# A change to a kernel

A Trainium2 kernel in Tile for eight cores. Each change is traced through the code before it is run; then its result is given, and at the end why.

## The inputs

From the reference program:

~~~python
D_MODEL = 1024
BATCH = 1
SEQ = 256
DEPTH = 2
N_MIXERS = 2
EPS = 1e-6
NSA_HEADS = 16
NSA_KV_GROUPS = 4
NSA_HEAD_DIM = 64
NSA_Q_DIM = NSA_HEADS * NSA_HEAD_DIM
NSA_KV_DIM = NSA_KV_GROUPS * NSA_HEAD_DIM
NSA_IN_COLS = NSA_Q_DIM + 6 * NSA_KV_DIM + 3 * NSA_HEADS
CMP_BLOCK = 32
CMP_STRIDE = 16
CMP_HIDDEN = 256
SEL_BLOCK = 64
SEL_TOP_N = 16
WINDOW = 512
Q_BLOCK = 128
SEL_Q_CHUNK = 16
REL_BUCKETS = 32
REL_MAX_DIST = 128
SSD_EXPAND = 2
SSD_D_INNER = SSD_EXPAND * D_MODEL
SSD_HEAD_DIM = 64
SSD_HEADS = SSD_D_INNER // SSD_HEAD_DIM
SSD_GROUPS = 8
SSD_STATE = 128
SSD_CONV = 4
SSD_CHUNK = 128
SSD_CONV_DIM = SSD_D_INNER + 2 * SSD_GROUPS * SSD_STATE
SSD_IN_COLS = SSD_D_INNER + SSD_CONV_DIM + SSD_HEADS
DT_MIN = 1e-3
DT_MAX = 1e-1
MLP_HIDDEN = 4 * D_MODEL
N_NSA_LAYERS = (DEPTH + 1) // 2
N_SSD_LAYERS = DEPTH // 2
kernel_name = 'nsa_mamba2_interleaved_trunk'
~~~

## The kernel

This version passes the check below. Parts that the changes do not touch are left out, as marked.

~~~python
import math
import ml_dtypes
import numpy as np
import concourse.bass as bass
from concourse import mybir
ALL = ("core_a", "core_b", "hbm")
BF = mybir.dt.bfloat16
F32 = mybir.dt.float32
FR = mybir.dt.float32r
ACT = mybir.ActivationFunctionType
OP = mybir.AluOpType
AX = mybir.AxisListType
ENG = mybir.EngineType
GROUPS = [list(range(8))]
EPS = 1e-6
NEG = -1e30
def input_shard_spec():
    return {
        "nsa_w_out": (None, None, ALL),
        "ssd_w_out": (None, None, ALL),
        "mlp_w_up": (None, None, ALL),
        "mlp_w_down": (None, None, ALL),
    }
def _bucket(dist):
    d = np.maximum(dist, 0)
    df = np.maximum(d, 1).astype(np.float32)
    large = 16 + (np.log(df / np.float32(16)) / np.float32(math.log(8.0)) * np.float32(16)).astype(np.int32)
    large = np.minimum(large, 31)
    return np.where(d < 16, d, large)
C_ID, C_M31, C_NID, C_U, C_ONE, C_U2, C_L, C_END = 0, 128, 130, 258, 386, 514, 642, 770
# ... lines 31 to 43 left out
def _onehot():
    c = np.zeros((33, 512), np.float32)
    dist = 255 - np.arange(512)
    bk = np.where(dist >= 0, _bucket(dist), 32)
    c[bk, np.arange(512)] = 1.0
    return c.astype(ml_dtypes.bfloat16)
def kernel(tc, ins, outs):
    nc = tc.nc
    with tc.sbuf_pool(name="sb", bufs=1) as sb, tc.psum_pool(name="ps", bufs=8) as psp:
        with tc.manual_schedule(engines={ENG.PE, ENG.Activation, ENG.DVE, ENG.SP}):
            rx = {}
            for n, w in (("o", 128), ("x1", 128), ("h10", 130), ("h11", 128), ("h12", 128), ("h13", 128), ("x2", 128), ("t2", 1), ("y", 256), ("x3", 128),
                         ("h30", 130), ("h31", 128), ("h32", 128), ("h33", 128), ("x4", 128)):
                for a in range(2):
                    rx[n, a] = sb.tile([128, 8, w], F32 if w == 1 else BF, name=f"rx_{n}{a}", tag=f"rx_{n}{a}")
            with tc.collective(replica_groups=GROUPS, shared_outs=[t[:] for t in rx.values()], sems=len(rx)) as cc:
                _body(tc, nc, ins, outs[0], sb, psp, cc, rx)
def _body(tc, nc, ins, out, sb, psp, cc, rcv):
    V, S, G, PE, DQ = nc.vector, nc.scalar, nc.gpsimd, nc.tensor, nc.sync
    H = range(2)
    def T(name, shape, dt=BF, tag=None):
        return sb.tile(shape, dt, name=name, tag=tag or name)
    def bank(dt=F32):
        return psp.tile([128, 512 if dt == F32 else 1024], dt, name="bk", tag="bk")
    def mm(o, l, r, st, sp):
        PE.matmul(o, lhsT=l, rhs=r, start=st, stop=sp)
    def coll(dst, src, **kw):
        recv = sems.pop(0)
        n = cc.remote_dma_broadcast_einops(dst, src, remote_sem=recv, **kw)
        cc.wait_inc(recv, n, acquire=[dst])
    def ag(dst, src):
        coll(dst, src, repeat="R p f -> S p R f")
    sems = list(cc.sems)
    S.preload_act_table_set("natural_log_exp_and_others")
    pid = DQ.partition_id()
    gidx = pid // 2
    pidg = G.partition_id()
    cst = nc.inline_tensor(_consts(), name="kconst")
    ohc = nc.inline_tensor(_onehot(), name="kbucket")
    cb = T("cb", [128, C_END])
    x_sb = T("x_sb", [128, 2, 1024])
    xr = ins["x"][0].rearrange("(a p) f -> p a f", p=128)
    nrm = T("nrm", [32, 128])
    S.dma_start(out=x_sb[:, 0], in_=xr[:, 0])
    S.dma_start(out=cb[:, 0:C_NID], in_=cst[:, 0:C_NID])
    S.dma_start(out=nrm[0:16, :], in_=ins["norm_mix_w"].rearrange("l (c d) -> (l c) d", d=128))
    S.dma_start(out=nrm[16:32, :], in_=ins["norm_mlp_w"].rearrange("l (c d) -> (l c) d", d=128))
    window, width = [], [3]
    small = []
    def later(o, i):
        small.append((o, i))
    def bulk(o, i):
        d = DQ.dma_start(out=o, in_=i)
        if len(window) >= width[0]:
            tc.add_manual_dep(d.ins, window[-width[0]], mybir.DependencyInfo(
                mybir.DependencyClass.Sync, mybir.DependencyReason.DATA), reason="bulk load window")
        window.append(d.ins.name)
        if small and width[0] == 3:
            o, i = small.pop(0)
            DQ.dma_start(out=o, in_=i)
    w_in = T("w_in", [128, 8, 512])
    wi = ins["nsa_w_in"][0].rearrange("(c p) n -> p c n", p=128)
    DQ.dma_start(out=w_in[:, :, 0:128], in_=wi[:, :, bass.ds(pid * 128, 128)])
    tab = T("tab", [33, 2])
    G.memset(tab[32:33, :], NEG)
    DQ.dma_start(out=tab[0:32, :], in_=ins["rel_table"][:, bass.ds(pid * 2, 2)])
    oh = T("oh", [33, 512])
    DQ.dma_start(out=oh[:], in_=ohc[:, :])
    def load_kv(j, i, f=bulk):
        f(w_in[:, :, 128 + 64 * j:192 + 64 * j], wi[:, :, bass.ds(gidx * 64 + (1024 + 256 * i), 64)])
    load_kv(0, 2, DQ.dma_start)
    load_kv(1, 4, DQ.dma_start)
    DQ.dma_start(out=x_sb[:, 1], in_=xr[:, 1])
    load_kv(2, 0)
    load_kv(3, 1)
    DQ.dma_start(out=cb[:, C_NID:C_U], in_=cst[:, C_NID:C_U])
    w1 = T("w1", [128, 32, 256])
    for q in range(4):
        for j, n in enumerate(("cmp_w1_k", "cmp_w1_v")):
            bulk(w1[64 * j:64 * j + 64, 8 * q:8 * q + 8], ins[n][0, 8 * q:8 * q + 8].rearrange("l d e -> d l e"))
    w2 = T("w2", [128, 2, 2, 64])
    load_kv(4, 3)
    DQ.dma_start(out=w2[:, 0], in_=ins["cmp_w2_k"][0].rearrange("(a p) d -> p a d", p=128))
    DQ.dma_start(out=w2[:, 1], in_=ins["cmp_w2_v"][0].rearrange("(a p) d -> p a d", p=128))
    load_kv(5, 5)
    DQ.dma_start(out=cb[:, C_U:C_END], in_=cst[:, C_U:C_END])
    w_o = T("w_o", [128, 8, 128])
    wor = ins["nsa_w_out"][0].rearrange("(r p) n -> p r n", p=128)
    xo_sb = T("xo_sb", [128, 2, 128])
    def load_up(l, up):
        u = ins["mlp_w_up"][l].rearrange("(c p) n -> p c n", p=128)
        for q in range(4):
            bulk(up[:, 2 * q:2 * q + 2], u[:, 2 * q:2 * q + 2])
    def load_dn(l, dn):
        d = ins["mlp_w_down"][l].rearrange("(r p m) n -> p r m n", p=128, m=4)
        for q in range(4):
            bulk(dn[q // 2][:, 2 * (q % 2):2 * (q % 2) + 2], d[:, 2 * q:2 * q + 2])
    pg = T("pg", [34, 128])
    for i in H:
        src = ins["nsa_k_gain" if i else "nsa_q_gain"]
        G.dma_start(out=pg[32 + i:33 + i, :].rearrange("p (r d) -> p r d", r=2),
                    in_=src[0:1, :].unsqueeze(1).to_broadcast([1, 2, 64]))
    G.dma_start(out=pg[0:32, 0:64], in_=ins["cmp_pe_k"][0])
    G.dma_start(out=pg[0:32, 64:128], in_=ins["cmp_pe_v"][0])
    wg48 = T("wg48", [128, 8, 48])
    G.dma_start(out=wg48[:], in_=wi[:, :, 2560:2608])
    ident = cb[:, C_ID:C_ID + 128]
    nident = cb[:, C_NID:C_NID + 128]
    ones = cb[:, C_ONE:C_ONE + 128]
    onec = cb[:, C_ONE:C_ONE + 1]
    U = cb[:, C_U:C_U + 128]
    wrm = T("wrm", [128, 128])
    V.memset(wrm[:], 0.0)
    epst = T("epst", [128, 1], F32)
    V.memset(epst[:], EPS)
    def warm(n, w=512):
        b = bank()
        for _ in range(n):
            mm(b[:, 0:w].rearrange("p (n k) -> p n k", k=128), wrm[:],
               wrm[:].unsqueeze(1).to_broadcast([128, w // 128, 128]), True, True)
    qz = T("qz", [128, 2, 256], FR)
    kk = T("kk", [128, 2, 256], FR)
    kcT = T("kcT", [128, 128], FR)
    va = T("va", [128, 2, 2, 65])
    V.memset(qz[:].bitcast(F32), 0.0)
    V.memset(kcT[:].bitcast(F32), 0.0)
    V.memset(va[:, :, :, 64:65], 1.0)
    vca = T("vca", [16, 65])
    V.memset(vca[:, 64:65], 1.0)
    pre = T("pre", [128, 4, 260])
    V.memset(pre[:, :, 0:4], 0.0)
    warm(7)
    idf = T("idf", [128, 128], F32)
    idr = T("idr", [128, 128], FR)
    xps = {}
    def xtrans(a):
        for q in H:
            b = xps[a, q] = bank(BF)
            for c in range(4):
                PE.transpose(b[:, c * 128:(c + 1) * 128], x_sb[:, a, (4 * q + c) * 128:(4 * q + c + 1) * 128], ident)
    xT = [[T(f"x{'hl'[q]}{a}", [128, 4, 128], FR) for q in H] for a in H]
    wfq = T("wfq", [128, 8, 256], FR)
    wfc = T("wfc", [128, 8, 128], FR)
    wfv = T("wfv", [128, 8, 134], FR)
    ssq = T("ssq", [128, 2], F32)
    ms = T("ms", [128, 2], F32)
# ... lines 190 to 194 left out
    def xevac(a, q, eng):
        o = xT[a][q][:].rearrange("p c t -> p (c t)")
        if eng is S:
            S.copy(o, xps[a, q][:, 0:512])
        else:
            V.tensor_copy(o, xps[a, q][:, 0:512])
    def fold_in(eng, o, lo, hi):
        eng.tensor_tensor(o, w_in[:, :, lo:hi], nw[:, 0:8].unsqueeze(2).to_broadcast([128, 8, hi - lo]), OP.mult)
    def xsq(a):
        S.activation(junk[:], x_sb[:, a, :], ACT.Square, accum_out=ssq[:, a:a + 1])
    def xstat(a):
        s = slice(a, a + 1)
        V.tensor_scalar(ms[:, s], ssq[:, s], 1.0 / 1024, EPS, OP.mult, OP.add)
        V.tensor_scalar(ems[:, s], ms[:, s], EPS, None, OP.mult)
        S.activation(lnm[:, s], ms[:, s], ACT.Ln)
        S.activation(rx[:, s], lnm[:, s], ACT.Exp, scale=-0.5)
        S.activation(nrx[:, s], rx[:, s], ACT.Copy, scale=-1.0)
    nw = T("nw", [128, 32], F32)
    peg = T("peg", [128, 34], F32)
    gq = T("gq", [128, 1], F32)
    gk = peg[:, 33:34]
    def norm_cols():
        b = bank(BF)
        PE.transpose(b[:, 0:32], nrm[:], ident[0:32, 0:32])
        V.tensor_copy(nw[:], b[:, 0:32])
    def gain_cols():
        b = bank(BF)
        PE.transpose(b[:, 0:34], pg[:], ident[0:34, 0:34])
        V.tensor_copy(peg[:], b[:, 0:34])
        V.tensor_scalar(gq[:], b[:, 32:33], 0.125, None, OP.mult)
    skew = nc.dram_tensor("skew", [2 * 128 * 512], BF)
    Tb = T("Tb", [128, 2, 400])
    tabb = T("tabb", [33, 2, 128])
    vrow = T("vrow", [128, 2, 512])
    def toeplitz():
        for h in H:
            b = bank()
            mm(b[:], tabb[:, h, :], oh[:], True, True)
            S.copy(vrow[:, h, :], b[:])
        G.dma_start(out=skew[:].rearrange("(h p i) -> p h i", h=2, p=128), in_=vrow[:])
    def toeplitz_read():
        for h in H:
            o = h * 128 * 512 + 127
            G.dma_start(out=Tb[:, h, :], in_=skew[o:o + 128 * 511].rearrange("(p i) -> p i", i=511)[:, 0:400])
    pbk, pbc, pbv = [None, None], [None, None], [None, None]
    qb = [bank(), bank()]
    def proj(o, a, w):
        for c in range(8):
            mm(o, xT[a][c // 4][:, c % 4], w(c), c == 0, c == 7)
    def proj_qk(a):
        proj(qb[a][:, 0:256], a, lambda c: wfq[:, c, :])
    def proj_c(a):
        pbc[a] = bank()
        proj(pbc[a][:, 0:128], a, lambda c: wfc[:, c, :])
    def proj_v(a):
        pbv[a] = bank()
        proj(pbv[a][:, 0:134], a, lambda c: wfv[:, c, :])
    def fold_g():
        G.tensor_tensor(wfv[:, :, 128:134].rearrange("p c (i h) -> p c i h", i=3),
                        wg48[:].rearrange("p c (i h) -> p c i h", i=3)[:, :, :, bass.ds(pidg * 2, 2)],
                        nw[:, 0:8].unsqueeze(2).unsqueeze(3).to_broadcast([128, 8, 3, 2]), OP.mult)
# ... lines 256 to 258 left out
    qn = T("qn", [128, 2, 2, 64], F32)
    kn = T("kn", [128, 2, 2, 2, 64], F32)
# ... lines 261 to 265 left out
    def norm_rows(a):
        ps = qb[a][:, 0:256]
        S.activation(sq[:, a], ps, ACT.Square)
        V.tensor_reduce(s4[:, a], sq[:, a].rearrange("p (g d) -> p g d", d=64), AX.X, OP.add)
        S.activation(r4[:, a], s4[:, a], ACT.Ln, scale=1.0 / 64, bias=ems[:, a:a + 1])
        S.activation(r4[:, a], r4[:, a], ACT.Exp, scale=-0.5)
        V.tensor_tensor(qn[:, a], ps[:, 0:128].rearrange("p (g d) -> p g d", d=64),
                        r4[:, a, 0:2].unsqueeze(2).to_broadcast([128, 2, 64]), OP.mult)
        for br in H:
            V.tensor_scalar(kn[:, a, br], ps[:, 128 + 64 * br:192 + 64 * br].unsqueeze(1).to_broadcast([128, 2, 64]),
                            r4[:, a, 2 + br:3 + br], None, OP.mult)
    def trans_q(a):
        ta = slice(a * 128, (a + 1) * 128)
        tb = bank()
        PE.transpose(tb[:, 0:128], qn[:, a].rearrange("p h d -> p (h d)"), idf[:])
        for h in H:
            hp = slice(64 * h, 64 * h + 64)
            S.activation(qz[hp, h, ta], tb[hp, 0:128], ACT.Copy, scale=gq[hp])
    def kc_rows(a):
        S.activation(kcv[:, a, :], pbc[a][:, 0:128], ACT.Copy, scale=rx[:, a:a + 1])
    def kc_cols(a):
        ta = slice(a * 128, (a + 1) * 128)
        tb = bank()
        PE.transpose(tb[:, 0:128], kcv[:, a, :], idf[:])
        t3 = tb[:, 0:128].rearrange("p (n l) -> p n l", l=16)
        V.tensor_tensor(kcA[:, ta].rearrange("p (n l) -> p n l", l=16), t3,
                        peg[:, 0:16].unsqueeze(1).to_broadcast([128, 8, 16]), OP.add)
        V.tensor_tensor(kcB[:, ta].rearrange("p (n l) -> p n l", l=16), t3,
                        peg[:, 16:32].unsqueeze(1).to_broadcast([128, 8, 16]), OP.add)
    def val_rows(a):
        S.activation(va[:, a, :, 0:64], pbv[a][:, 0:128].rearrange("p (b d) -> p b d", d=64), ACT.Copy,
                     scale=rx[:, a:a + 1])
    def key_cols(a):
        ta = slice(a * 128, (a + 1) * 128)
        tb = bank()
        PE.transpose(tb[:, 0:128], kn[:, a, 0].rearrange("p h d -> p (h d)"), idf[:])
        PE.transpose(tb[:, 128:256], kn[:, a, 1].rearrange("p h d -> p (h d)"), idf[:])
        V.tensor_scalar(kk[:, :, ta], tb[:, 0:256].rearrange("p (j t) -> p j t", t=128), gk, None, OP.mult)
    def gates(a):
        S.activation(ge[:, a, :], pbv[a][:, 128:134], ACT.Exp, scale=nrx[:, a:a + 1])
        V.tensor_scalar(ge[:, a, :], ge[:, a, :], 1.0, None, OP.add)
        V.reciprocal(gate[:, a, :], ge[:, a, :])
        if a == 0:
            V.tensor_scalar(gate[:, 0, 0:2], gate[:, 0, 0:2], cb[:, C_M31:C_M31 + 1], None, OP.mult)
# ... lines 310 to 313 left out
    def scores_mm(a):
        n = 128 * (a + 1)
        if a == 0:
            sS[0, 0] = bank()
        for h in H:
            b = sS[0, 0] if a == 0 else bank()
            o = (b[:, h * 256:(h + 1) * 256] if a == 0 else b[:]).rearrange("p (b k) -> p b k", b=2)
            sS[a, h, "v"] = o
            mm(o, qz[:, h, a * 128:(a + 1) * 128], kk[:, :, 0:n], True, False)
            mm(o, ident, Tb[:, h:h + 1, 128 - 128 * a:256].to_broadcast([128, 2, n]), False, True)
    def scores_max(a):
        if a == 0:
            V.tensor_reduce(mx[:, a].rearrange("p h b -> p (h b)"), sS[0, 0][:].rearrange("p (b k) -> p b k", b=4),
                            AX.X, OP.max)
        else:
            for h in H:
                V.tensor_reduce(mx[:, a, h, :], sS[a, h, "v"], AX.X, OP.max)
        V.tensor_copy(mxb[:, a], mx[:, a])
    sT = {}
    def scoresT(a):
        ta = slice(a * 128, (a + 1) * 128)
        for kb in range(a + 1):
            b = sT[a, kb] = bank()
            o4 = b[:].rearrange("p (h b t) -> p h b t", h=2, b=2)
            for br in H:
                mm(o4[:, :, br, :], kk[:, br, kb * 128:(kb + 1) * 128], qz[:, :, ta], br == 0, False)
            off = 128 - 128 * a + 128 * kb
            for h in H:
                mm(o4[:, h], Tb[:, h, off:off + 128], ident.unsqueeze(1).to_broadcast([128, 2, 128]), False, False)
    pt = {}
    def expT(a):
        for kb in range(a + 1):
            b = sT[a, kb]
            for h in H:
                for br in H:
                    j = h * 2 + br
                    mm(b[:, j * 128:(j + 1) * 128], mxb[:, a, h, br:br + 1].to_broadcast([128, 128]), nident,
                       False, j == 3)
            p = pt[a, kb] = T(f"pt{a}{kb}", [128, 4, 128])
            S.activation(p[:].rearrange("p j t -> p (j t)"), b[:], ACT.Exp)
    hs = T("hs", [128, 2, 2, 16], F32)
    hid = T("hid", [128, 2, 2, 16])
    def compress():
        hb = [bank(), bank()]
        for e in H:
            for l in range(32):
                for j in H:
                    pj = slice(64 * j, 64 * j + 64)
                    src = kcA if l < 16 else kcB
                    rhs = src[pj, :].rearrange("p (n l) -> p n l", l=16)[:, (l // 16):(l // 16) + 15, l % 16]
                    mm(hb[j][:, e * 16:e * 16 + 15], w1[pj, l, e * 128:(e + 1) * 128], rhs, l == 0, l == 31)
        return hb
    def compress_out(hb):
        hv = [hb[j][:, 0:32].rearrange("p (e n) -> p e n", e=2)[:, :, 0:15] for j in H]
        for j in H:
            S.activation(hs[:, j, :, 0:15], hv[j], ACT.Exp, scale=-1.0)
        sv = hs[:, :, :, 0:15]
        S.activation(sv, sv, ACT.Ln, bias=1.0)
        S.activation(sv, sv, ACT.Exp, scale=-1.0)
        for j in H:
            V.tensor_tensor(hid[:, j, :, 0:15], hs[:, j, :, 0:15], hv[j], OP.mult)
    def compress_w2():
        b = bank()
        for j in H:
            for e in H:
                mm(b[0:15, 64 * j:64 * j + 64], hid[:, j, e, 0:15], w2[:, j, e, :], e == 0, e == 1)
        return b
    kcn = T("kcn", [16, 2, 64], F32)
    css = T("css", [16, 1], F32)
    cs2 = T("cs2", [16, 64], F32)
    def cmp_norm(b):
        S.activation(cs2[0:15], b[0:15, 0:64], ACT.Square, accum_out=css[0:15])
        S.activation(css[0:15], css[0:15], ACT.Ln, scale=1.0 / 64, bias=epst[0:15, 0:1])
        S.activation(css[0:15], css[0:15], ACT.Exp, scale=-0.5)
        V.tensor_copy(vca[0:15, 0:64], b[0:15, 64:128])
        V.tensor_scalar(kcn[0:15], b[0:15, 0:64].unsqueeze(1).to_broadcast([15, 2, 64]), css[0:15], None, OP.mult)
    def cmp_cols():
        t = bank()
        PE.transpose(t[:, 0:15], kcn[0:15].rearrange("p a d -> p (a d)"), idf[0:15, 0:15])
        V.tensor_scalar(kcT[:, 0:15], t[:, 0:15], gk, None, OP.mult)
    def cols(h, a):
        return Tb[:, h, 144 - 128 * a:400 - 128 * a].rearrange("p (n l) -> p n l", l=16)[:, :, 15]
    ptc = T("ptc", [16, 2, 2, 128])
    def cmp_scores():
        b2 = bank()
        for a in H:
            for h in H:
                o = b2[:, (a * 2 + h) * 16:(a * 2 + h) * 16 + 16]
                mm(o, qz[:, h, a * 128:(a + 1) * 128], kcT[:, 0:16], True, False)
                mm(o, ident, cols(h, a), False, True)
        V.tensor_reduce(mc[:].rearrange("p a h -> p (a h)"),
                        b2[:, 0:64].rearrange("p (j n) -> p j n", j=4)[:, :, 0:15], AX.X, OP.max)
# ... lines 406 to 411 left out
        for a in H:
            for h in H:
                mm(o4[:, a, h], mc[:, a, h:h + 1].to_broadcast([128, 128]), nident, False, a == 1 and h == 1)
        S.activation(ptc[0:15].rearrange("p a h t -> p (a h t)"), bc[0:15, :], ACT.Exp)
    ot = [T(f"ot{a}", [128, 128]) for a in H]
    tmp = T("otmp", [128, 2, 3, 2, 64])
    rd = T("rd", [128, 2, 6], F32)
    obk = {}
    def pv(a):
        ob = obk[a] = bank()
        for h in H:
            for br in H:
                o = ob[:, ((1 + br) * 2 + h) * 65:((1 + br) * 2 + h + 1) * 65]
                for kb in range(a + 1):
                    mm(o, pt[a, kb][:, h * 2 + br, :], va[:, kb, br, :], kb == 0, kb == a)
    obc = {}
    def pvc(a):
        ob = obc[a] = bank()
        for h in H:
            mm(ob[:, h * 65:(h + 1) * 65], ptc[0:15, a, h, :], vca[0:15, :], True, True)
    tbk, gate_ins = {}, {}
    def attn_pre(a):
        o3 = obk[a][:, 130:390].rearrange("p (j d) -> p j d", d=65)
        V.reciprocal(rd[:, a, 2:6].unsqueeze(2), o3[:, :, 64:65])
        V.tensor_tensor(rd[:, a, 2:6], rd[:, a, 2:6], gate[:, a, 2:6], OP.mult)
        V.tensor_tensor(tmp[:, a, 1:3].rearrange("p b h d -> p (b h) d"), o3[:, :, 0:64],
                        rd[:, a, 2:6].unsqueeze(2).to_broadcast([128, 4, 64]), OP.mult)
    def attn_mid(a):
        t = tbk[a] = bank()
        for br in (1, 2):
            mm(t[:, 0:128], tmp[:, a, br].rearrange("p h d -> p (h d)"), ident, br == 1, False)
    def attn_out(a):
        o3 = obc[a][:, 0:130].rearrange("p (j d) -> p j d", d=65)
        V.reciprocal(rd[:, a, 0:2].unsqueeze(2), o3[:, :, 64:65])
        for h in H:
            V.tensor_scalar(tmp[:, a, 0, h], o3[:, h, 0:64], rd[:, a, h:h + 1], gate[:, a, h:h + 1], OP.mult, OP.mult)
        t = tbk[a]
        mm(t[:, 0:128], tmp[:, a, 0].rearrange("p h d -> p (h d)"), ident, False, True)
        gate_ins["o", a] = V.tensor_copy(ot[a][:], t[:, 0:128]).ins.name
        ag(rcv["o", a][:], ot[a][:])
    x_own = T("x_own0", [128, 256], F32)
    x_ownn = T("x_ownn", [128, 256], F32, tag="sq")
    nwo = T("nwo", [128, 3])
    nwf = T("nwf", [128, 3], F32)
    def own_slice():
        b = bank(BF)
        for a in H:
            PE.transpose(b[:, a * 128:(a + 1) * 128], xo_sb[:, a, :], ident)
        S.copy(x_own[:], b[:, 0:256])
    cwt = T("cwt", [128, 4, 8], F32)
    dg = T("dg", [128, 4, 4, 128], tag="x_sb")
    drow2 = T("drow2", [1, 4, 64])
    dcol = T("dcol", [128, 2], F32)
    aneg = T("aneg", [128, 4], F32)
    def ssd_consts():
        b = bank(BF)
        for i in range(4):
            PE.transpose(b[:, i * 8:i * 8 + 8], crow[:, i * 128:(i + 1) * 128], ident[0:8, 0:8])
        V.tensor_copy(cwt[:].rearrange("p a b -> p (a b)"), b[:, 0:32])
        V.tensor_copy(drow2[:], drow[:].unsqueeze(2).to_broadcast([1, 4, 64]))
        b = bank()
        for i in H:
            mm(b[:, i:i + 1], drow2[:, 2 * i:2 * i + 2, :].rearrange("p a d -> p (a d)"), onec[0:1], True, True)
        V.tensor_copy(dcol[:], b[:, 0:2])
    def decay_rate():
        S.activation(aneg[:], hrow[:, 1, :], ACT.Exp)
        V.tensor_scalar(aneg[:], aneg[:], -1.0, None, OP.mult)
    def behind(i, other, why):
        tc.add_manual_dep(i.ins, other, mybir.DependencyInfo(
            mybir.DependencyClass.Sync, mybir.DependencyReason.DATA), reason=why)
    def conv_diag():
        for i in (2, 3, 0, 1):
            d = G.tensor_tensor(dg[:, i], ident.unsqueeze(1).to_broadcast([128, 4, 128]),
                                cwt[:, i, 0:4].unsqueeze(2).to_broadcast([128, 4, 128]), OP.mult)
            behind(d, gate_ins[1, 1], "behind the gathers of x1")
    V.tensor_copy(idf[:], ident)
    V.tensor_copy(idr[:], ident)
    xsq(0)
    xtrans(0)
# ... lines 491 to 493 left out
    xstat(0)
    V.tensor_copy(tabb[:], tab[:].unsqueeze(2).to_broadcast([33, 2, 128]))
    warm(5)
    fold_in(V, wfq[:, :, 0:128], 0, 128)
    toeplitz()
# ... lines 499 to 510 left out
    gain_cols()
    warm(3)
    norm_rows(1)
    trans_q(0)
# ... lines 515 to 539 left out
    val_rows(1)
    up, dn = [None, None], [None, None]
    crow = T("crow", [8, 512])
    brow = T("brow", [128, 512])
    G.memset(brow[:], 0.0)
    G.memset(crow[:], 0.0)
    later(xo_sb[:], xr[:, :, bass.ds(pid * 128, 128)])
    for i, src in enumerate((ins["norm_mlp_w"][0:1], ins["norm_mix_w"][1:2], ins["norm_mlp_w"][1:2])):
        later(nwo[:, i:i + 1], src[:, bass.ds(pid * 128, 128)].rearrange("o p -> p o"))
    cw, cbias = ins["ssd_conv_w"][0], ins["ssd_conv_b"]
    for (o, n, off) in ((0, 256, pid * 256), (256, 128, pid * 128 + 2048), (384, 128, pid * 128 + 3072)):
        later(crow[0:4, o:o + n], cw[:, bass.ds(off, n)])
        later(brow[0:1, o:o + n], cbias[:, bass.ds(off, n)])
    later(crow[4:5, 0:256], ins["ssd_norm_w"][:, bass.ds(pid * 256, 256)])
    drow = T("drow", [1, 4])
    later(drow[:], ins["ssd_d"][:, bass.ds(pid * 4, 4)])
    hrow = T("hrow", [128, 2, 4])
    later(hrow[:, 0, :], ins["ssd_dt_bias"][:, bass.ds(pid * 4, 4)].to_broadcast([128, 4]))
    later(hrow[:, 1, :], ins["ssd_a_log"][:, bass.ds(pid * 4, 4)].to_broadcast([128, 4]))
    up[0] = T("up0", [128, 8, 512], tag="wfq")
    dn0a = T("dn0a", [128, 4, 4, 128], tag="wfc")
    dn0b = T("dn0b", [128, 2144], tag="wfv")
    dn0 = [dn0a[:], dn0b[:, 0:2048].rearrange("p (r m n) -> p r m n", r=4, m=4)]
    dn[0] = lambda r: dn0[r // 4][:, r % 4]
    load_up(0, up[0])
    for q in H:
        bulk(w_o[:, 4 * q:4 * q + 4], wor[:, 4 * q:4 * q + 4])
    load_dn(0, dn0)
    w_s = T("w_s", [128, 8, 260])
    w_x = T("w_x", [128, 8, 256])
    w_z = T("w_z", [128, 8, 256])
    ws = ins["ssd_w_in"][0].rearrange("(c p) n -> p c n", p=128)
    bulk(w_s[:, :, 256:260], ws[:, :, bass.ds(pid * 4 + 6144, 4)])
    def load_ws(o, n, off):
        for q in H:
            bulk(w_s[:, 4 * q:4 * q + 4, o:o + n], ws[:, 4 * q:4 * q + 4, bass.ds(off, n)])
    load_ws(0, 128, pid * 128 + 4096)
    w_so = T("w_so", [128, 16, 128])
    wsr = ins["ssd_w_out"][0].rearrange("(r p) n -> p r n", p=128)
    cmp_cols()
    own_slice()
# ... lines 581 to 589 left out
    for a in H:
        attn_mid(a)
    warm(2)
    attn_out(0)
    warm(2)
    attn_out(1)
    warm(2)
    V.tensor_copy(nwf[:], nwo[:])
    gate_ins["f"] = V.tensor_scalar(x_ownn[:], x_own[:], nwf[:, 0:1], None, OP.mult).ins.name
    window[-3:] = [gate_ins["f"]] * 3
    load_ws(128, 128, pid * 128 + 5120)
    ssd_consts()
    up1dn1 = T("up1dn1", [128, 8192], tag="w1")
    up[1] = up1dn1[:, 0:4096].rearrange("p (c n) -> p c n", c=8)
    dn1 = up1dn1[:, 4096:8192].rearrange("p (r m n) -> p r m n", r=8, m=4)
    xf = {}
    xg = {}
    xfn = {}
    own = {}
    def residual(n, a, b, prev, prevn, r=None):
        p = b[:, 0:128]
        if r is not None:
            t = T(f"ms{n}{a}", [128, 128], F32)
            V.tensor_tensor(t[:], p, r, OP.mult)
            p = t[:]
        xb = T(f"xb{n}{a}", [128, 128])
        gate_ins[n, a] = V.scalar_tensor_tensor(xb[:], p, nwf[:, n - 1:n], prevn, OP.mult, OP.add).ins.name
        g = xg[n, a] = rcv[f"x{n}", a]
        ag(g[:], xb[:])
        x = xf[n, a] = T(f"xf{n}{a}", [128, 128], F32)
        V.tensor_tensor(x[:], p, prev, OP.add)
        q = T(f"xq{n}{a}", [128, 128], tag=f"xq{a}")
        S.activation(q[:], x[:], ACT.Square)
        own[n, a] = b, q
    def own_sum(n, a, o):
        b, q = own[n, a]
        mm(b[:, 128:129], q[:], onec, True, True)
        if o.dtype == F32:
            V.tensor_copy(o, b[:, 128:129])
        else:
            V.tensor_copy(o[:, 0:1], b[:, 128:129])
            V.tensor_tensor(o[:, 1:2], b[:, 128:129], o[:, 0:1], OP.subtract)
    def scaled(n, a):
        x = xfn[n, a] = T(f"xn{n}{a}", [128, 128], F32, tag={(1, 0): "kn", (1, 1): "vrow", (2, 0): "xl0", (2, 1): "xl1"}[n, a])
        S.activation(x[:], xf[n, a][:], ACT.Copy, scale=nwf[:, n:n + 1])
    def all_sum(n, a, i):
        t = T(f"ts{n}{a}", [128, 1], FR)
        with nc.allow_low_precision(reason="the sum of eight runs in fp32"):
            V.tensor_reduce(t[:], i, AX.XY, OP.add)
        return t
    def out_proj(n, a, w, src, k, prev, prevn):
        b = bank()
        for r in range(k):
            mm(b[:, 0:128], w[:, r, :], src(r), r == 0, r == k - 1)
        residual(n, a, b, prev, prevn)
    hT = {}
    r2 = {}
    def up_mm(l, n, a, m):
        g = xg[n, a]
        b = bank()
        for c in range(8):
            mm(b[:, 0:128], up[l][:, c].rearrange("p (q m) -> p m q", m=4)[:, m], g[:, c, :], c == 0, c == 7)
        w = 130 if m == 0 else 128
        h = T(f"hT{n}{a}{m}", [128, w], tag=f"hT{a}{m}")
        if m == 0:
            own_sum(n, a, h[:, 128:130])
        rl = T(f"rl{n}{a}{m}", [128, 128], F32, tag=f"rl{a}{m}")
        S.activation(rl[:], b[:, 0:128], ACT.Relu)
        V.tensor_tensor(h[:, 0:128], rl[:], rl[:], OP.mult)
        ag(rcv[f"h{n}{m}", a][:], h[:])
    def mlp_stats(n, a, last):
        t = all_sum(n, a, rcv[f"h{n}0", a][:, :, 128:130])
        if last:
            src, w = t[:].bitcast(F32), 1
        else:
            b = bank()
            mm(b[:, 0:128], t[:].to_broadcast([128, 128]), idr[:], True, True)
            src, w = b[:, 0:128], 128
        l = T(f"ml{n}{a}", [128, w], F32)
        S.activation(l[:], src, ACT.Ln, scale=1.0 / 1024, bias=epst[:, 0:1])
        r2[n, a] = T(f"r2{n}{a}", [128, w], F32)
        S.activation(r2[n, a][:], l[:], ACT.Exp, scale=-1.0)
    db = {}
    def down(l, n, a, m):
        if m == 0:
            db[n, a] = bank()
        o = db[n, a][:, 0:128]
        for r in range(8):
            h = rcv[f"h{n}{m}", a][:, r, 0:128]
            w = dn[l](r)[:, m, :]
            first, last = m == 0 and r == 0, m == 3 and r == 7
            if l == 0:
                mm(o, w, h, first, last)
            else:
                mm(o, h, w, first, last)
    def mlp_out(n, a):
        residual(n + 1, a, db[n, a], xf[n, a][:], xfn[n, a][:], r2[n, a][:])
    def send_sum(n, a):
        n -= 1
        t = T(f"t{n + 1}{a}", [128, 1], F32)
        own_sum(n + 1, a, t[:])
        ag(rcv[f"t{n + 1}", a][:], t[:])
        scaled(n + 1, a)
    for a in H:
        out_proj(1, a, w_o, lambda r, a=a: rcv["o", a][:, r, :], 8, x_own[:, a * 128:(a + 1) * 128],
                 x_ownn[:, a * 128:(a + 1) * 128])
        scaled(1, a)
        warm(2)
    conv_diag()
    window[-3:] = [gate_ins[1, 1]] * 3
    for q in H:
        bulk(w_x[:, 4 * q:4 * q + 4], ws[:, 4 * q:4 * q + 4, bass.ds(pid * 256 + 2048, 256)])
    for a in H:
        for m in range(4):
            up_mm(0, 1, a, m)
    decay_rate()
    down(0, 1, 0, 0)
    down(0, 1, 0, 1)
    down(0, 1, 0, 2)
    mlp_stats(1, 0, False)
    down(0, 1, 0, 3)
    mlp_out(1, 0)
    down(0, 1, 1, 0)
    down(0, 1, 1, 1)
    mlp_stats(1, 1, False)
    down(0, 1, 1, 2)
    send_sum(2, 0)
    down(0, 1, 1, 3)
    dn[1] = lambda r: dn1[:, r]
    window[-3:] = [gate_ins[2, 0]] * 3
    for q in H:
        bulk(w_z[:, 4 * q:4 * q + 4], ws[:, 4 * q:4 * q + 4, bass.ds(pid * 256, 256)])
    load_up(1, up[1])
    for q in range(4):
        bulk(w_so[:, 4 * q:4 * q + 4], wsr[:, 4 * q:4 * q + 4])
    load_dn(1, [dn1[:, 0:4], dn1[:, 4:8]])
    st = {}
    def stat_sum(a):
        st["t", a] = all_sum(2, a, rcv["t2", a][:])
    def stat(a):
        t = st["t", a]
        b = bank()
        mm(b[:, 0:128], t[:].to_broadcast([128, 128]), idr[:], True, True)
        l = T(f"sl{a}", [128, 129], F32)
        R = st["R", a] = T(f"R{a}", [128, 129], F32)
        S.activation(l[:, 128:129], t[:].bitcast(F32), ACT.Ln, scale=1.0 / 1024, bias=epst[:, 0:1])
        S.activation(l[:, 0:128], b[:, 0:128], ACT.Ln, scale=1.0 / 1024, bias=epst[:, 0:1])
        S.activation(R[:], l[:], ACT.Exp, scale=-0.5)
    def ssd_dt(a):
        g = xg[2, a]
        b = st["db", a] = bank()
        for c in range(8):
            mm(b[:, 0:4], g[:, c, :], w_s[:, c, 256:260], c == 0, c == 7)
    def softplus_in(a):
        b, R = st["db", a], st["R", a]
        dtu = st["dtu", a] = T(f"dtu{a}", [128, 4], F32)
        V.scalar_tensor_tensor(dtu[:], b[:, 0:4], R[:, 128:129], hrow[:, 0, :], OP.mult, OP.add)
        dta = st["dta", a] = T(f"dta{a}", [128, 4], F32)
        S.activation(dta[:], dtu[:], ACT.Abs)
        S.activation(dta[:], dta[:], ACT.Exp, scale=-1.0)
        S.activation(dta[:], dta[:], ACT.Ln, bias=1.0)
    def softplus(a):
        dtu, dta = st["dtu", a], st["dta", a]
        dt = st["dt", a] = T(f"dt{a}", [128, 4], F32)
        V.scalar_tensor_tensor(dt[:], dtu[:], 0.0, dta[:], OP.max, OP.add)
        av = st["av", a] = T(f"av{a}", [128, 4])
        V.tensor_tensor(av[:], dt[:], aneg[:], OP.mult)
        La = st["La", a] = T(f"La{a}", [128, 4, 128])
        (G if a else V).tensor_tensor(La[:], cb[:, C_L:C_L + 128].unsqueeze(1).to_broadcast([128, 4, 128]),
                        av[:].unsqueeze(2).to_broadcast([128, 4, 128]), OP.mult)
    def ssd_proj(a, key, m0):
        g = xg[2, a]
        b = st[key, a] = bank()
        for i in range(2):
            m = m0 + i
            for c in range(8):
                w = {"X": w_x, "BC": w_s, "Z": w_z}[key][:, c, i * 128:(i + 1) * 128]
                mm(b[:, i * 128:(i + 1) * 128], w, g[:, c, :], c == 0, c == 7)
    def Rb(a, n):
        return st["R", a][:, 0:128].unsqueeze(1).to_broadcast([128, n, 128])
    def pre_evac(a, key, m0):
        V.tensor_tensor(pre[:, m0:m0 + 2, 4 + a * 128:132 + a * 128],
                        st[key, a][:, 0:256].rearrange("p (m t) -> p m t", m=2), Rb(a, 2), OP.mult)
    def conv(a, key, m0):
        b = st["c" + key, a] = bank()
        for i in range(2):
            m = m0 + i
            o = b[:, i * 128:(i + 1) * 128]
            for k in range(4):
                mm(o, dg[:, m, k, :], pre[:, m, 1 + k + a * 128:129 + k + a * 128], k == 0, False)
            mm(o, brow[:, m * 128:(m + 1) * 128], ones, False, True)
    xbc = T("xbc", [128, 4, 256], tag="xh0")
    E01 = T("E01", [128, 2, 4, 128], tag="xh1")
    M01 = T("M01", [128, 2, 4, 128], tag="junk")
    def silu1(a, key):
        e = st["s" + key, a] = T(f"s{key}{a}", [128, 256], F32)
        src = st["u", a] if key == "Z" else st["c" + key, a]
        S.activation(e[:], src[:, 0:256], ACT.Exp, scale=-1.0)
    def silu2(a, key):
        e = st["s" + key, a]
        S.activation(e[:], e[:], ACT.Ln, bias=1.0)
    def silu3(a, key):
        e = st["s" + key, a]
        S.activation(e[:], e[:], ACT.Exp, scale=-1.0)
    def silu4(a, key, m0):
        V.tensor_tensor(xbc[:, m0:m0 + 2, a * 128:(a + 1) * 128], st["s" + key, a][:].rearrange("p (m t) -> p m t", m=2),
                        st["c" + key, a][:, 0:256].rearrange("p (m t) -> p m t", m=2), OP.mult)
    def z_evac(a):
        u = st["u", a] = T(f"u{a}", [128, 256], F32)
        V.tensor_tensor(u[:].rearrange("p (m t) -> p m t", m=2), st["Z", a][:, 0:256].rearrange("p (m t) -> p m t", m=2),
                        Rb(a, 2), OP.mult)
    def xt(a):
        b = bank(BF)
        for i in H:
            PE.transpose(b[:, i * 128:(i + 1) * 128], xbc[:, i, a * 128:(a + 1) * 128], ident)
        X = st["X", a] = T(f"X{a}", [128, 4, 64])
        V.tensor_tensor(X[:], b[:, 0:256].rearrange("p (h d) -> p h d", h=4),
                        st["dt", a][:].unsqueeze(2).to_broadcast([128, 4, 64]), OP.mult)
    def cbt(a):
        b = bank()
        ta = slice(a * 128, (a + 1) * 128)
        c = st["cbm", a] = T(f"cbm{a}", [128, (a + 1) * 128])
        mm(b[:, 0:128], xbc[:, 2, ta], xbc[:, 3, ta], True, True)
        if a:
            mm(b[:, 128:256], xbc[:, 2, 0:128], xbc[:, 3, ta], True, True)
        V.tensor_tensor(c[:], b[:, 0:128 * (a + 1)], cb[:, C_U:C_U + 128 * (a + 1)], OP.mult)
    def decay_mm(a):
        b = st["eb", a] = bank()
        for h in range(4):
            mm(b[:, h * 128:(h + 1) * 128], st["La", a][:, h, :], U, True, True)
        if a:
            b = st["eb", 2] = bank()
            for h in range(4):
                o = b[:, h * 128:(h + 1) * 128]
                mm(o, st["La", 0][:, h, :], ones, True, False)
                mm(o, st["av", 1][:, h:h + 1].to_broadcast([128, 128]), U, False, True)
    E2 = T("E2", [128, 4, 128])
    M2 = T("M2", [128, 4, 128])
    def decay_exp(k):
        E = st["E", k] = E01[:, k] if k < 2 else E2[:]
        S.activation(E.rearrange("p h t -> p (h t)"), st["eb", k][:], ACT.Exp)
    def decay_mask(a):
        V.tensor_tensor(M01[:, a], st["E", a], st["cbm", a][:, 0:128].unsqueeze(1).to_broadcast([128, 4, 128]), OP.mult)
        if a:
            V.tensor_tensor(M2[:], st["E", 2], st["cbm", 1][:, 128:256].unsqueeze(1).to_broadcast([128, 4, 128]),
                            OP.mult)
    def ymm(a):
        b = bank()
        for h in range(4):
            pp = slice(64 * (h % 2), 64 * (h % 2) + 64)
            o = b[pp, (h // 2) * 128:(h // 2 + 1) * 128]
            mm(o, st["X", a][:, h, :], M01[:, a, h, :], True, a == 0)
            if a:
                mm(o, st["X", 0][:, h, :], M2[:, h, :], False, True)
        st["yb", a] = b
    def yout1a(a):
        b = st["yb", a]
        y = st["y", a] = T(f"y{a}", [128, 256], F32)
        for i in H:
            V.scalar_tensor_tensor(y[:, i * 128:(i + 1) * 128], xbc[:, i, a * 128:(a + 1) * 128], dcol[:, i:i + 1],
                                   b[:, i * 128:(i + 1) * 128], OP.mult, OP.add)
    def yout1b(a):
        y = st["y", a]
        V.tensor_tensor(y[:], y[:], st["u", a][:], OP.mult)
    def yout2(a):
        y = st["y", a]
        V.tensor_tensor(y[:], y[:], st["sZ", a][:], OP.mult)
    def ynorm1(a):
        s = T(f"ysq{a}", [128, 256])
        S.activation(s[:], st["y", a][:], ACT.Square)
        b = st["nb", a] = bank()
        for i in H:
            mm(b[:, 0:128], ones, s[:, i * 128:(i + 1) * 128], i == 0, i == 1)
    def ynorm2a(a):
        ry = st["ry", a] = T(f"ry{a}", [128, 128], F32)
        S.activation(ry[:], st["nb", a][:, 0:128], ACT.Ln, scale=1.0 / 256, bias=epst[:, 0:1])
        S.activation(ry[:], ry[:], ACT.Exp, scale=-0.5)
    def ynorm2b(a):
        y, ry = st["y", a], st["ry", a]
        yn = T(f"yn{a}", [128, 256])
        for i in H:
            V.scalar_tensor_tensor(yn[:, i * 128:(i + 1) * 128], y[:, i * 128:(i + 1) * 128], cwt[:, i, 4:5], ry[:],
                                   OP.mult, OP.mult)
        ag(rcv["y", a][:], yn[:])
    def wso(a):
        out_proj(3, a, w_so, lambda r: rcv["y", a][:, r // 2, (r % 2) * 128:(r % 2 + 1) * 128], 16, xf[2, a][:],
                 xfn[2, a][:])
    BC, X, Z = ("BC", 2), ("X", 0), ("Z", 4)
    ssd_dt(0)
    mlp_out(1, 1)
    stat_sum(0)
    stat(0)
    ssd_proj(0, *BC)
    send_sum(2, 1)
    ssd_proj(0, *X)
    softplus_in(0)
    pre_evac(0, *BC)
    pre_evac(0, *X)
    conv(0, *BC)
    ssd_dt(1)
    stat_sum(1)
    softplus(0)
    stat(1)
    conv(0, *X)
    silu1(0, "BC")
    silu2(0, "BC")
    silu3(0, "BC")
    silu4(0, *BC)
    silu1(0, "X")
    ssd_proj(1, *BC)
    silu2(0, "X")
    softplus_in(1)
    pre_evac(1, *BC)
    silu3(0, "X")
    cbt(0)
    decay_mm(0)
    decay_exp(0)
    silu4(0, *X)
    ssd_proj(1, *X)
    conv(1, *BC)
    xt(0)
    pre_evac(1, *X)
    decay_mask(0)
    softplus(1)
    ssd_proj(0, *Z)
    silu1(1, "BC")
    conv(1, *X)
    silu2(1, "BC")
    z_evac(0)
    ymm(0)
    silu3(1, "BC")
    silu1(0, "Z")
    silu4(1, *BC)
    silu1(1, "X")
    silu2(0, "Z")
    yout1a(0)
    silu2(1, "X")
    cbt(1)
    ssd_proj(1, *Z)
    yout1b(0)
    silu3(0, "Z")
    silu3(1, "X")
    yout2(0)
    decay_mm(1)
    silu4(1, *X)
    decay_exp(1)
    xt(1)
    z_evac(1)
    ynorm1(0)
    decay_exp(2)
    silu1(1, "Z")
    decay_mask(1)
    ymm(1)
    warm(4)
    ynorm2a(0)
    ynorm2b(0)
    silu2(1, "Z")
    yout1a(1)
    silu3(1, "Z")
    yout1b(1)
    yout2(1)
    warm(3)
    ynorm1(1)
    ynorm2a(1)
    wso(0)
    warm(3)
    ynorm2b(1)
    up_mm(1, 3, 0, 0)
    up_mm(1, 3, 0, 1)
    wso(1)
    up_mm(1, 3, 0, 2)
    up_mm(1, 3, 0, 3)
    down(1, 3, 0, 0)
    down(1, 3, 0, 1)
    xt3 = T("xt3", [128, 256], F32)
    b = bank()
    for a in H:
        PE.transpose(b[:, a * 128:(a + 1) * 128], xf[3, a][:], idf[:])
    for m in range(4):
        up_mm(1, 3, 1, m)
    S.copy(xt3[:], b[:, 0:256])
    mlp_stats(3, 0, True)
    def finish(a):
        ob = T(f"ob{a}", [128, 128])
        ob_ins[a] = V.scalar_tensor_tensor(ob[:], db[3, a][:, 0:128], r2[3, a][:], xt3[:, a * 128:(a + 1) * 128],
                                           OP.mult, OP.add).ins.name
        ag(rcv["x4", a][:], ob[:])
    def store(a):
        d = DQ.dma_start(out=out[0, a * 128:(a + 1) * 128, :], in_=rcv["x4", a][:].rearrange("p r d -> p (r d)"))
        if a == 0:
            tc.add_manual_dep(d.ins, ob_ins[1], mybir.DependencyInfo(
                mybir.DependencyClass.Sync, mybir.DependencyReason.DATA), reason="behind the last gather")
# ... lines 982 to 986 left out
    down(1, 3, 1, 1)
    mlp_stats(3, 1, True)
    down(1, 3, 1, 2)
    down(1, 3, 1, 3)
# ... lines 991 to 994 left out
~~~

## The check

Each version is built for the chip and then run in the instruction-level simulator with its race detector on. The run must end, and the outputs must be finite and agree with the reference within bounds. A version can fail by a data race, a semaphore race, a deadlock, NaN or inf, wrong values, a read of memory that it has not written, or a refusal by the build. The simulator fills memory that was never written with NaN and refuses most reads of bytes that still belong to an earlier tile. Tile gives a tile its slot at its first write; tiles of one tag take their slots in the order in which the code first writes them, while other ready work may be reordered; a deadlock over slots is found when the kernel is built.

## Change 1, to the kernel above

~~~diff
--- before.py
+++ after.py
@@ -462,6 +462,8 @@
     dg = T("dg", [128, 4, 4, 128], tag="x_sb")
     drow2 = T("drow2", [1, 4, 64])
     dcol = T("dcol", [128, 2], F32)
+    um = T("um", [128, 256], tag="vrow")
+    cwh = T("cwh", [128, 2], F32)
     aneg = T("aneg", [128, 4], F32)
     def ssd_consts():
         b = bank(BF)
@@ -472,7 +474,9 @@
         b = bank()
         for i in H:
             mm(b[:, i:i + 1], drow2[:, 2 * i:2 * i + 2, :].rearrange("p a d -> p (a d)"), onec[0:1], True, True)
-        V.tensor_copy(dcol[:], b[:, 0:2])
+        V.tensor_scalar(dcol[:], b[:, 0:2], 0.5, None, OP.mult)
+        V.tensor_scalar(um[:], cb[:, C_U:C_U + 256], 0.125, None, OP.mult)
+        V.tensor_scalar(cwh[:], cwt[:, 0:2, 4], 0.5, None, OP.mult)
     def decay_rate():
         S.activation(aneg[:], hrow[:, 1, :], ACT.Exp)
         V.tensor_scalar(aneg[:], aneg[:], -1.0, None, OP.mult)
@@ -630,7 +634,7 @@
             V.tensor_copy(o[:, 0:1], b[:, 128:129])
             V.tensor_tensor(o[:, 1:2], b[:, 128:129], o[:, 0:1], OP.subtract)
     def scaled(n, a):
-        x = xfn[n, a] = T(f"xn{n}{a}", [128, 128], F32, tag={(1, 0): "kn", (1, 1): "vrow", (2, 0): "xl0", (2, 1): "xl1"}[n, a])
+        x = xfn[n, a] = T(f"xn{n}{a}", [128, 128], F32, tag={(1, 0): "kn", (1, 1): "qn", (2, 0): "xl0", (2, 1): "xl1"}[n, a])
         S.activation(x[:], xf[n, a][:], ACT.Copy, scale=nwf[:, n:n + 1])
     def all_sum(n, a, i):
         t = T(f"ts{n}{a}", [128, 1], FR)
@@ -660,14 +664,15 @@
     def mlp_stats(n, a, last):
         t = all_sum(n, a, rcv[f"h{n}0", a][:, :, 128:130])
         if last:
-            src, w = t[:].bitcast(F32), 1
-        else:
-            b = bank()
-            mm(b[:, 0:128], t[:].to_broadcast([128, 128]), idr[:], True, True)
-            src, w = b[:, 0:128], 128
-        l = T(f"ml{n}{a}", [128, w], F32)
-        S.activation(l[:], src, ACT.Ln, scale=1.0 / 1024, bias=epst[:, 0:1])
-        r2[n, a] = T(f"r2{n}{a}", [128, w], F32)
+            r = r2[n, a] = T(f"r2{n}{a}", [128, 1], F32)
+            V.tensor_scalar(r[:], t[:].bitcast(F32), 1.0 / 1024, EPS, OP.mult, OP.add)
+            V.reciprocal(r[:], r[:])
+            return
+        b = bank()
+        mm(b[:, 0:128], t[:].to_broadcast([128, 128]), idr[:], True, True)
+        l = T(f"ml{n}{a}", [128, 128], F32)
+        S.activation(l[:], b[:, 0:128], ACT.Ln, scale=1.0 / 1024, bias=epst[:, 0:1])
+        r2[n, a] = T(f"r2{n}{a}", [128, 128], F32)
         S.activation(r2[n, a][:], l[:], ACT.Exp, scale=-1.0)
     db = {}
     def down(l, n, a, m):
@@ -716,13 +721,14 @@
     send_sum(2, 0)
     down(0, 1, 1, 3)
     dn[1] = lambda r: dn1[:, r]
-    window[-3:] = [gate_ins[2, 0]] * 3
-    for q in H:
-        bulk(w_z[:, 4 * q:4 * q + 4], ws[:, 4 * q:4 * q + 4, bass.ds(pid * 256, 256)])
-    load_up(1, up[1])
-    for q in range(4):
-        bulk(w_so[:, 4 * q:4 * q + 4], wsr[:, 4 * q:4 * q + 4])
-    load_dn(1, [dn1[:, 0:4], dn1[:, 4:8]])
+    def late_loads():
+        window[-3:] = [gate_ins[2, 1]] * 3
+        for q in H:
+            bulk(w_z[:, 4 * q:4 * q + 4], ws[:, 4 * q:4 * q + 4, bass.ds(pid * 256, 256)])
+        load_up(1, up[1])
+        for q in range(4):
+            bulk(w_so[:, 4 * q:4 * q + 4], wsr[:, 4 * q:4 * q + 4])
+        load_dn(1, [dn1[:, 0:4], dn1[:, 4:8]])
     st = {}
     def stat_sum(a):
         st["t", a] = all_sum(2, a, rcv["t2", a][:])
@@ -757,11 +763,12 @@
         La = st["La", a] = T(f"La{a}", [128, 4, 128])
         (G if a else V).tensor_tensor(La[:], cb[:, C_L:C_L + 128].unsqueeze(1).to_broadcast([128, 4, 128]),
                         av[:].unsqueeze(2).to_broadcast([128, 4, 128]), OP.mult)
-    def ssd_proj(a, key, m0):
+    def ssd_proj(a, key, m0, part=H):
         g = xg[2, a]
-        b = st[key, a] = bank()
-        for i in range(2):
-            m = m0 + i
+        if 0 in part:
+            st[key, a] = bank()
+        b = st[key, a]
+        for i in part:
             for c in range(8):
                 w = {"X": w_x, "BC": w_s, "Z": w_z}[key][:, c, i * 128:(i + 1) * 128]
                 mm(b[:, i * 128:(i + 1) * 128], w, g[:, c, :], c == 0, c == 7)
@@ -781,19 +788,17 @@
     xbc = T("xbc", [128, 4, 256], tag="xh0")
     E01 = T("E01", [128, 2, 4, 128], tag="xh1")
     M01 = T("M01", [128, 2, 4, 128], tag="junk")
-    def silu1(a, key):
+    def tanh(a, key):
         e = st["s" + key, a] = T(f"s{key}{a}", [128, 256], F32)
         src = st["u", a] if key == "Z" else st["c" + key, a]
-        S.activation(e[:], src[:, 0:256], ACT.Exp, scale=-1.0)
-    def silu2(a, key):
-        e = st["s" + key, a]
-        S.activation(e[:], e[:], ACT.Ln, bias=1.0)
-    def silu3(a, key):
-        e = st["s" + key, a]
-        S.activation(e[:], e[:], ACT.Exp, scale=-1.0)
-    def silu4(a, key, m0):
-        V.tensor_tensor(xbc[:, m0:m0 + 2, a * 128:(a + 1) * 128], st["s" + key, a][:].rearrange("p (m t) -> p m t", m=2),
-                        st["c" + key, a][:, 0:256].rearrange("p (m t) -> p m t", m=2), OP.mult)
+        S.activation(e[:], src[:, 0:256], ACT.Tanh, scale=0.5)
+    def silu(a, key, m0):
+        V.scalar_tensor_tensor(xbc[:, m0:m0 + 2, a * 128:(a + 1) * 128],
+                               st["s" + key, a][:].rearrange("p (m t) -> p m t", m=2), 1.0,
+                               st["c" + key, a][:, 0:256].rearrange("p (m t) -> p m t", m=2), OP.add, OP.mult)
+    def z_gate(a):
+        e = st["sZ", a]
+        V.scalar_tensor_tensor(e[:], e[:], 1.0, st["u", a][:], OP.add, OP.mult)
     def z_evac(a):
         u = st["u", a] = T(f"u{a}", [128, 256], F32)
         V.tensor_tensor(u[:].rearrange("p (m t) -> p m t", m=2), st["Z", a][:, 0:256].rearrange("p (m t) -> p m t", m=2),
@@ -812,7 +817,7 @@
         mm(b[:, 0:128], xbc[:, 2, ta], xbc[:, 3, ta], True, True)
         if a:
             mm(b[:, 128:256], xbc[:, 2, 0:128], xbc[:, 3, ta], True, True)
-        V.tensor_tensor(c[:], b[:, 0:128 * (a + 1)], cb[:, C_U:C_U + 128 * (a + 1)], OP.mult)
+        V.tensor_tensor(c[:], b[:, 0:128 * (a + 1)], um[:, 0:128 * (a + 1)], OP.mult)
     def decay_mm(a):
         b = st["eb", a] = bank()
         for h in range(4):
@@ -848,9 +853,6 @@
         for i in H:
             V.scalar_tensor_tensor(y[:, i * 128:(i + 1) * 128], xbc[:, i, a * 128:(a + 1) * 128], dcol[:, i:i + 1],
                                    b[:, i * 128:(i + 1) * 128], OP.mult, OP.add)
-    def yout1b(a):
-        y = st["y", a]
-        V.tensor_tensor(y[:], y[:], st["u", a][:], OP.mult)
     def yout2(a):
         y = st["y", a]
         V.tensor_tensor(y[:], y[:], st["sZ", a][:], OP.mult)
@@ -859,17 +861,21 @@
         S.activation(s[:], st["y", a][:], ACT.Square)
         b = st["nb", a] = bank()
         for i in H:
-            mm(b[:, 0:128], ones, s[:, i * 128:(i + 1) * 128], i == 0, i == 1)
-    def ynorm2a(a):
-        ry = st["ry", a] = T(f"ry{a}", [128, 128], F32)
-        S.activation(ry[:], st["nb", a][:, 0:128], ACT.Ln, scale=1.0 / 256, bias=epst[:, 0:1])
-        S.activation(ry[:], ry[:], ACT.Exp, scale=-0.5)
-    def ynorm2b(a):
-        y, ry = st["y", a], st["ry", a]
+            mm(b[:, 0:1], s[:, i * 128:(i + 1) * 128], onec, i == 0, i == 1)
+    def ynorm2(a):
+        b = st["nb", a]
+        v = T(f"yv{a}", [128, 1], F32)
+        V.tensor_scalar(v[:], b[:, 0:1], 1.0 / 1024, EPS, OP.mult, OP.add)
+        w = T(f"yw{a}", [128, 1], FR)
+        G.tensor_scalar(w[:], v[:], -0.5, None, OP.pow)
+        st["yw", a] = w
+    def ynorm3(a):
+        y, b = st["y", a], st["nb", a]
+        mm(b[:, 128:256], st["yw", a][:].to_broadcast([128, 128]), idr[:], True, True)
         yn = T(f"yn{a}", [128, 256])
         for i in H:
-            V.scalar_tensor_tensor(yn[:, i * 128:(i + 1) * 128], y[:, i * 128:(i + 1) * 128], cwt[:, i, 4:5], ry[:],
-                                   OP.mult, OP.mult)
+            V.scalar_tensor_tensor(yn[:, i * 128:(i + 1) * 128], y[:, i * 128:(i + 1) * 128], cwh[:, i:i + 1],
+                                   b[:, 128:256], OP.mult, OP.mult)
         ag(rcv["y", a][:], yn[:])
     def wso(a):
         out_proj(3, a, w_so, lambda r: rcv["y", a][:, r // 2, (r % 2) * 128:(r % 2 + 1) * 128], 16, xf[2, a][:],
@@ -877,83 +883,74 @@
     BC, X, Z = ("BC", 2), ("X", 0), ("Z", 4)
     ssd_dt(0)
     mlp_out(1, 1)
+    late_loads()
+    ssd_proj(0, *BC, [0])
     stat_sum(0)
     stat(0)
-    ssd_proj(0, *BC)
+    ssd_proj(0, *BC, [1])
     send_sum(2, 1)
     ssd_proj(0, *X)
     softplus_in(0)
     pre_evac(0, *BC)
+    conv(0, *BC)
     pre_evac(0, *X)
-    conv(0, *BC)
+    stat_sum(1)
     ssd_dt(1)
-    stat_sum(1)
+    stat(1)
     softplus(0)
-    stat(1)
     conv(0, *X)
-    silu1(0, "BC")
-    silu2(0, "BC")
-    silu3(0, "BC")
-    silu4(0, *BC)
-    silu1(0, "X")
+    softplus_in(1)
+    S.preload_act_table_set("exp_and_others")
     ssd_proj(1, *BC)
-    silu2(0, "X")
-    softplus_in(1)
+    softplus(1)
+    tanh(0, "BC")
     pre_evac(1, *BC)
-    silu3(0, "X")
-    cbt(0)
+    tanh(0, "X")
+    silu(0, *BC)
+    ssd_proj(1, *X)
+    silu(0, *X)
     decay_mm(0)
     decay_exp(0)
-    silu4(0, *X)
-    ssd_proj(1, *X)
     conv(1, *BC)
+    pre_evac(1, *X)
+    cbt(0)
+    tanh(1, "BC")
     xt(0)
-    pre_evac(1, *X)
     decay_mask(0)
-    softplus(1)
     ssd_proj(0, *Z)
-    silu1(1, "BC")
     conv(1, *X)
-    silu2(1, "BC")
+    silu(1, *BC)
+    tanh(1, "X")
     z_evac(0)
     ymm(0)
-    silu3(1, "BC")
-    silu1(0, "Z")
-    silu4(1, *BC)
-    silu1(1, "X")
-    silu2(0, "Z")
+    tanh(0, "Z")
+    silu(1, *X)
+    cbt(1)
     yout1a(0)
-    silu2(1, "X")
-    cbt(1)
+    z_gate(0)
+    decay_mm(1)
+    decay_exp(1)
+    yout2(0)
     ssd_proj(1, *Z)
-    yout1b(0)
-    silu3(0, "Z")
-    silu3(1, "X")
-    yout2(0)
-    decay_mm(1)
-    silu4(1, *X)
-    decay_exp(1)
+    decay_exp(2)
+    ynorm1(0)
     xt(1)
+    decay_mask(1)
+    ynorm2(0)
+    ymm(1)
     z_evac(1)
-    ynorm1(0)
-    decay_exp(2)
-    silu1(1, "Z")
-    decay_mask(1)
-    ymm(1)
+    tanh(1, "Z")
+    ynorm3(0)
+    yout1a(1)
+    z_gate(1)
+    yout2(1)
     warm(4)
-    ynorm2a(0)
-    ynorm2b(0)
-    silu2(1, "Z")
-    yout1a(1)
-    silu3(1, "Z")
-    yout1b(1)
-    yout2(1)
+    ynorm1(1)
+    warm(2)
+    ynorm2(1)
+    wso(0)
+    ynorm3(1)
     warm(3)
-    ynorm1(1)
-    ynorm2a(1)
-    wso(0)
-    warm(3)
-    ynorm2b(1)
     up_mm(1, 3, 0, 0)
     up_mm(1, 3, 0, 1)
     wso(1)
~~~

### Trace

1. Inventory, in the diff's order.
 - New tiles `um` [128,256] bf16 on tag `vrow`, and `cwh` [128,2] F32 on its own tag.
 - `ssd_consts`: `dcol` is halved, `um` = 0.125 × `cb[:, C_U:C_U+256]`, `cwh` = 0.5 × `cwt[:, 0:2, 4]`.
 - `scaled`: xn11 moves from tag `vrow` to `qn`.
 - `mlp_stats`: the last layer uses DVE only. The other branch keeps its shapes.
 - The late weight loads become `late_loads()`, gated on `gate_ins[2, 1]`.
 - `ssd_proj` gains `part`. `silu1..4` become `tanh`/`silu`/`z_gate`, and `yout1b` goes.
 - `cbt` multiplies by `um`. `ynorm` is rebuilt in three parts, with a GpSimd pow and a matmul into columns 128:256 of the same bank.
 - The tail order is rewritten, with a second `preload_act_table_set`.

2. Tag `vrow`. The slot's old tile is [128,2,512] bf16, 2048 B; `um` needs 512 B. `vrow` is written by `S.copy(vrow[:, h, :], b[:])` and last read by the DMA into `skew`, both in `toeplitz()` early in the kernel. `um` is first written in `ssd_consts()`, after `attn_out`. Could xn11 still claim the slot? Its tag is now `qn`, so among printed lines `vrow` holds two tiles in code order.

3. Tag `qn`: `qn` is 2·2·64·4 = 1024 B, xn11 is 512 B. `qn` is read by `trans_q`, which belongs to the attention phase; xn11 is written by `scaled(1, 1)` after `out_proj`, and lives until `mlp_out(1, 1)`. Lines 515 to 539, with the second `trans_q`, are left out, but its output feeds `qz` for attention, which precedes `out_proj`.

4. Constants. `cwt` is copied from PSUM columns 0:32 before `cwh` reads index 4 of blocks 0 and 1; row 4 of `crow` is `ssd_norm_w`, 256 columns wide, which is two blocks. `cb[:, C_U:C_U+256]` is columns 258 to 513, U then ones, loaded by the `C_U:C_END` DMA. The same ranges served `cbt` before.

5. Do the factors cancel? `silu` gives (tanh(c/2)+1)·c = 2·silu(c). So B, C and x are each doubled: C·B is ×4, X is ×2, and together ×8. `um` carries 0.125, so `ymm` is exact. The skip is 2x · 0.5·D, exact. `z_gate` gives 2·silu(z), so `y` is ×2. The sum of squares is ×4 over 256 features, and 1/1024 makes it the true mean before `EPS` is added. `cwh` supplies the last 0.5. Every factor is accounted for.

6. `ynorm1`: lhsT is s[:, i·128:(i+1)·128] (feature × token) and rhs is `onec` [128,1], so the output is [token,1], accumulated over i = 0, 1. `ynorm2` reads b[:,0:1] on DVE into `v` in SBUF. GpSimd then reads `v`, not PSUM, which the Trainium skill demands, since GpSimd has no PSUM access. `ynorm3`: out[m,n] = Σ_t w[t]·I[t,n] = w[n], so the token is on the free axis as `y` needs. `w` is FR, like `t` in `mlp_stats`, which uses the same broadcast lhsT against `idr`.

7. Does the matmul into columns 128:256 collide with the read of column 0? The chain b → `v` → `w` → matmul orders them. `start=True` clears the bank's bits, not its data, and column 0 is already consumed. In `yn`, only `b[:, 128:256]` comes from PSUM, so the one-PSUM-input rule holds. `silu` also has one PSUM input (`c`); `z_gate` has both in SBUF starting at partition 0.

8. GpSimd pow writing FR: `fold_g` already writes FR on GpSimd. The Trainium skill does not say whether pow is allowed there. `v` is at least `EPS`, so the result is finite. This stays a small doubt.

9. Tail order, writers before readers.
 - For a = 0: `stat(0)` precedes `softplus_in(0)`; `conv(0, BC)` follows its `pre_evac`; `tanh` precedes `silu`; `cbt(0)` and `decay_exp(0)` precede `decay_mask(0)`; `xt(0)` precedes `ymm(0)`; `z_evac`, `tanh Z`, `z_gate`, `yout2`, `ynorm1` run in order.
 - For a = 1: `send_sum(2,1)` precedes `stat_sum(1)`; `stat(1)` precedes `softplus_in(1)`; `softplus(1)` precedes `decay_mm(1)`; `silu(1, BC)` precedes `cbt(1)`; `silu(1, X)` precedes `xt(1)`; `decay_exp(2)` precedes `decay_mask(1)`; `z_gate(1)` follows `z_evac(1)`. `ynorm3(1)` precedes `wso(1)`.
 - No printed call names a removed function.

10. PSUM banks, 8 slots, live in code order. After `ssd_proj(0, BC, [0])`: db[1,1], the dt bank and BC0, then `stat(0)` makes 4. After `send_sum(2,1)` and X: 3. At `conv(0, X)`: cBC0, dt1 and cX0. Around `decay_mm(1)`: yb0 has been released by `yout1a(0)`, so eb1 and eb2, then Z1 and nb0, then yb1 after eb2 has gone. No point nears 8, so a first write never waits on a reader later in the code. In `ssd_proj`, the second call with [1] skips `bank()` and finds `st["BC", 0]`; group 0 is complete before group 1's start clears the bits.

11. `late_loads()` runs after `mlp_out(1, 1)`, where `residual(2, 1, ...)` sets `gate_ins[2, 1]`; no KeyError. The gate is earlier in code, so SP waits only backwards. `w_z` is written before `ssd_proj(0, Z)`, up1 and dn1 before `up_mm(1, ...)`, `w_so` before `wso(0)`. Gathers keep their order of pops: x2, t2, y0, x30, y1.

12. Activation functions after the second preload: Tanh, Exp, Square, Copy, Relu. Is an Ln left behind it? `stat(1)` and `softplus_in(1)` precede the preload on the Activation queue, whose order is manual. The last `mlp_stats` returns before Ln, and the ry Ln is gone. The skill's page on ScalarE puts exp and tanh in one set, with the cheap functions in every set.

13. `mlp_stats` last: 1/(t/1024 + EPS) equals the former Exp(−Ln(...)), in shape [128,1], as `finish` uses it per token. SBUF use shrinks: two 512 B `ry` tiles go, and a few small columns come.

14. Weighing. No certain fault was found. The riskiest new access is PE's write into the `nb` bank after DVE's read of column 0, closed by `mm(b[:, 128:256], st["yw", a][:]...)` depending on `yw`, hence on `v`. What is left is whether the build accepts pow on GpSimd, and the unseen uses of tag `qn`. The forecast is a pass.

Verdict before the run: it passes the check (chance of passing: 86 in 100).

### Result

The version was refused by the build.

~~~text
AssertionError: tensor_scalar on nc.gpsimd: op0=pow and op1=bypass must each be one of bypass, add, subtract, mult, max, min, is_equal, is_gt, is_ge, is_le, is_lt, the Pool engine's TENSOR_SCALAR op set (neuron-cc: NCC_IXCG966 "Instruction engine check failed (Pool)"; a bit-vector op pair is a Vector-engine-only form there, NCC_IBIR766). not_equal and the bit-vector ops run on nc.vector.tensor_scalar; divide, pow, mod and abs_max on neither engine's tensor_scalar
~~~

## Why change 1 failed

Another version passed the same check. Against the failing version:

~~~diff
--- before.py
+++ after.py
@@ -156,6 +156,8 @@
     V.memset(wrm[:], 0.0)
     epst = T("epst", [128, 1], F32)
     V.memset(epst[:], EPS)
+    mhalf = T("mhalf", [128, 1], F32)
+    V.memset(mhalf[:], -0.5)
     def warm(n, w=512):
         b = bank()
         for _ in range(n):
@@ -867,7 +869,7 @@
         v = T(f"yv{a}", [128, 1], F32)
         V.tensor_scalar(v[:], b[:, 0:1], 1.0 / 1024, EPS, OP.mult, OP.add)
         w = T(f"yw{a}", [128, 1], FR)
-        G.tensor_scalar(w[:], v[:], -0.5, None, OP.pow)
+        G.tensor_tensor(w[:], v[:], mhalf[:], OP.pow)
         st["yw", a] = w
     def ynorm3(a):
         y, b = st["y", a], st["nb", a]
~~~

The build stops at `G.tensor_scalar(w[:], v[:], -0.5, None, OP.pow)` in the new `ynorm2`. `G` is `nc.gpsimd` and `op0` is pow. The deciding rule comes from the message: a `tensor_scalar` on the Pool engine may use only bypass, add, subtract, mult, max, min and the comparisons is_equal, is_gt, is_ge, is_le and is_lt. Pow is not in that set. The message adds that divide, pow, mod and abs_max are on neither engine's `tensor_scalar`, so the Vector engine would not take this form either. The refusal depends on the instruction, its ops and the engine alone; no shape, slot or order of events enters.

The repair removes it with `G.tensor_tensor(w[:], v[:], mhalf[:], OP.pow)`, with the exponent in a tile written by `V.memset(mhalf[:], -0.5)`. Both inputs are [128,1] F32 in SBUF, and the result is still v to the power -0.5, written to the same FR tile. The arithmetic is unchanged and the instruction is now a form the build accepts. That cures the fault and does not merely silence the check: the version with it passed.

On a chip. The build refuses this version, so no program exists and nothing reaches a chip.

The trace in hindsight. Step 8 reached the right line and let it go. It noted "The Trainium skill does not say whether pow is allowed there", then answered with "`v` is at least `EPS`, so the result is finite" and "This stays a small doubt". Finiteness is a question of value, not of legality. Its precedent, "`fold_g` already writes FR on GpSimd", settles only the output dtype: that line is `G.tensor_tensor` with `OP.mult`, another instruction and another op. The printed code showed the gap: no printed line of the passing kernel uses `OP.pow`, and none issues `tensor_scalar` on `G`, so its printed part gave the form no support. Step 14 still listed the question as open, yet ranked the PE write above it and forecast a pass.

Step 12 also overreached a little: the ScalarE page names relu, copy, identity and abs as cheap functions in every set. The passing version keeps that preload and those functions. The factors in step 5 hold on recount: 2·2·2·0.125 is 1, and 4/1024 is 1/256.

To carry over. When a change brings in an instruction, op and engine combination that no printed passing line uses, check that exact triple for legality. A precedent for the dtype or for a different instruction on that engine does not cover it: here pow was refused in Pool `tensor_scalar` and accepted in Pool `tensor_tensor`.
